# A change to a kernel

A Trainium2 kernel in raw Bass. Each change is traced through the code before it is run; then its result is given, and at the end why.

## The inputs

From the reference program:

~~~python
D_MODEL = 1024
BATCH = 1
SEQ = 256
DEPTH = 2
DA_HEADS = 4
DA_HEAD_DIM = 64
DA_WIDTH = DA_HEADS * 2 * DA_HEAD_DIM
CONV_CH = 512
CONV_WIDTH = 31
SB_HEADS = 8
SB_HEAD_DIM = 64
SB_WIDTH = SB_HEADS * SB_HEAD_DIM
N_BRANCH = 3
Q_BLOCK = 128
ROPE_THETA = 10000.0
MAX_POS_OFFSET = 1024
EPS = 1e-6
NEG_INF = -1e30
IN_SIZES = (DA_WIDTH, DA_WIDTH, DA_WIDTH, 2 * CONV_CH, SB_WIDTH, SB_WIDTH, SB_WIDTH, N_BRANCH * D_MODEL)
IN_COLS = sum(IN_SIZES)
IN_SPLITS = tuple(int(v) for v in np.cumsum(IN_SIZES)[:-1])
N_EXPERTS = 64
TOP_K = 8
N_GROUPS = 8
TOPK_GROUPS = 4
EXPERT_FF = 256
SHARED_FF = 256
ROUTED_SCALE = 2.5
EXPERT_BLOCK = 128
CTX_LEN = 256
GRID_W = 64
N_EVEN = (DEPTH + 1) // 2
N_ODD = DEPTH // 2
M_HEADS = 4
M_HEAD_DIM = D_MODEL // M_HEADS
M_WIDTH = M_HEADS * M_HEAD_DIM
M_CHUNK = 128
M_CONV = 3
P_WINDOWS = (2, 4, 8, 16)
P_GROUPS = len(P_WINDOWS)
P_GROUP_DIM = D_MODEL // P_GROUPS
P_WIDTH = P_GROUPS * P_GROUP_DIM
AB_WIDTH = M_WIDTH + P_WIDTH
def setup_inputs(seed=0):
    out = dict(first_inputs(seed))
    for name, value in second_inputs(seed + 1).items():
        if name != "x":
            out[name + "_2"] = value
    return out
def setup_inputs(seed=0):
    import zlib
    import numpy as np
    out = dict(_drawn_inputs(seed))
    spreads = {}
    factors = {'norm_mix_g': 4.078,
     'qn_g': 5.141,
     'kn_g': 6.735,
     'lam_q1': 4.167,
     'lam_k1': 6.063,
     'subln_g': 4.576,
     'b_dw': 5.315,
     'conv_ln_g': 6.273,
     'conv_ln_b': 8.0,
     'b_proj_b': 5.381,
     'g_pre_2': 3.778,
     'g_post_2': 7.163,
     'ab_mnorm_2': 22.421,
     'ab_pool_scale_2': 8.0,
     'c_sink_2': 64.0,
     'lam_q2': 2.858}
    for name, (base, spread) in spreads.items():
        noise = np.random.default_rng([zlib.crc32(name.encode()), seed]).standard_normal(out[name].shape)
        drawn = base * np.exp(spread * noise) if base else spread * noise
        out[name] = __import__('jax').numpy.asarray(drawn.astype(out[name].dtype))
    for name, factor in factors.items():
        out[name] = (out[name] * factor).astype(out[name].dtype)
    return out
~~~

## The kernel

This version passes the check below. Parts that the changes do not touch are left out, as marked.

~~~python
import math
from contextlib import ExitStack
import numpy as np
import concourse.bass as bass
from concourse import mybir
F32 = mybir.dt.float32
I32 = mybir.dt.int32
U32 = mybir.dt.uint32
ALU = mybir.AluOpType
ACT = mybir.ActivationFunctionType
AX = mybir.AxisListType.X
P = 128
D = 1024
# ... lines 14 to 25 left out
LN_EXP = "natural_log_exp_and_others"
# ... lines 27 to 32 left out
PAUSE = "pause"
CONST_COLS = {}
def make_consts():
    p = np.arange(P)
    cols = []
# ... lines 38 to 63 left out
    before = np.where(p[:, None] < p[None, :], 0.0, NEG)
# ... lines 65 to 93 left out
class Signal:
    def __init__(self, sem, name, table, ps):
        self.sem, self.name, self.table, self.ps, self.n = sem, name, table, ps, 0
    def __call__(self, *key, ps=None):
        self.n += 1
        if key:
            assert key not in self.table, key
            self.table[key] = (self.sem, self.n)
            if ps is not None:
                self.ps[key] = ps
        return self.sem, 1
    def also(self, *key):
        assert key not in self.table, key
        self.table[key] = (self.sem, self.n)
    def all(self):
        return self.sem, self.n
class Kit:
    def __init__(self, nc, ctx, I, consts, out):
        self.nc, self.ctx, self.I, self.consts, self.out = nc, ctx, I, consts, out
        self.te, self.ac, self.ve, self.gp, self.sp = nc.tensor, nc.scalar, nc.vector, nc.gpsimd, nc.sync
        self.ev, self.ps = {}, {}
        self.pe = Signal(self.sem("matmul_done"), "pe", self.ev, self.ps)
        self.act = Signal(self.sem("act_done"), "act", self.ev, self.ps)
        self.dve = Signal(self.sem("dve_done"), "dve", self.ev, self.ps)
        self.pool = Signal(self.sem("pool_done"), "pool", self.ev, self.ps)
# ... lines 119 to 125 stand in the diff
        self.until = [() for _ in range(8)]
        self.rot, self.turn, self.te_seen = list(range(8)), 0, {}
        self.items, self.flat = [], {}
    def sem(self, name):
        return self.ctx.enter_context(self.nc.semaphore(name))
    def sb(self, name, shape):
        return self.ctx.enter_context(self.nc.sbuf_tensor(name, shape, F32))
    def bank(self, *until, only=None):
        if only is None:
            only = self.rot[self.turn % len(self.rot)]
            self.turn += 1
        for key in self.until[only]:
            sem, value = yield key
            if self.te_seen.get(sem.name, 0) < value:
                self.te.wait_ge(sem, value)
                self.te_seen[sem.name] = value
        self.until[only] = until
        return self.banks[only]
# ... lines 144 to 149 left out
        if self.over or (self.need is not None and self.need not in K.ev):
# ... lines 151 to 157 left out
def run(K, programs, lasting=()):
# ... lines 159 to 177 left out
    for _ in range(n):
        yield PAUSE
def meet(K, eng, own, name, wait=True):
    K.ev[("end", name, own.name)] = own.all()
    if wait:
        for other in ("pe", "act", "dve", "pool"):
            sem, value = yield ("end", name, other)
            if value > 0 and not (other == "pe" and own.name == "pe"):
                eng.wait_ge(sem, value)
def products(te, o, pairs, first=True, last=True, lax=False):
    for i, (l, r) in enumerate(pairs):
        ins = te.matmul(o, l, r, start=(first and i == 0), stop=(last and i == len(pairs) - 1), skip_group_check=lax)
    return ins
class Arena:
    def __init__(self, K, at=0):
        self.K, self.at = K, at
# ... lines 194 to 203 left out
def memory(K):
    nc, ctx = K.nc, K.ctx
    K.cst = K.sb("cst", [P, K.consts.shape[1]])
    K.ring_t = K.sb("ring", [P, UNITS * UNIT])
    K.xT = K.sb("xT", [P, 8, 512])
    K.hT = K.sb("hT", [P, 4096])
    K.par = K.sb("par", [P, 928])
    K.ar = K.sb("ar", [P, AR_COLS])
    K.banks = [ctx.enter_context(nc.psum_tensor(f"ps{i}", [P, 512], F32)) for i in range(8)]
    K.wdw = [K.sb(f"wdw{l}", [P, 124]) for l in range(LAYERS)]
    K.pmisc = K.sb("pmisc", [P, P])
    K.cosT, K.sinT = K.sb("cosT", [P, 256]), K.sb("sinT", [P, 256])
    K.landed = [K.sem(f"ring_landed{i}") for i in range(UNITS + 1)]
    K.mod_kept = [nc.dram_tensor(f"mod_kept{i}", (8, D), F32).ap() for i in range(4)]
    K.s_more = [[K.sem(f"more_landed{l}{i}") for i in range(2)] for l in range(LAYERS)]
    K.more = [[Signal(K.sem(f"more_{n}{l}"), n, K.ev, K.ps) for n in ("pe", "act", "dve")] for l in range(LAYERS)]
    K.h = K.hT[:, 0:2048].rearrange("p (k t) -> p k t", k=8)
    K.merged = K.hT[:, 2048:4096].rearrange("p (k t) -> p k t", k=8)
    K.ident, K.ones = C(K, "ident"), C(K, "ones")
    at = [0]
    def col(n):
# ... lines 225 to 228 left out
    K.craw = col(24).rearrange("p (c k) -> p c k", c=3)
    K.cact = col(24).rearrange("p (c k) -> p c k", c=3)
    K.bmod = [col(48).rearrange("p (j k) -> p j k", j=6) for _ in range(LAYERS)]
    K.bmod2 = [col(24).rearrange("p (j k) -> p j k", j=3) for _ in range(2)]
    K.gmix, K.gffn, K.gpre, K.gpost = [[col(8) for _ in range(2)] for _ in range(4)]
    K.brow = [col(64) for _ in range(LAYERS)]
    K.bgate, K.sink = col(4), col(16)
    K.mods = [col(48).rearrange("p (c j k) -> p c j k", c=1, j=6) for _ in range(LAYERS)]
    K.mods2 = [col(48).rearrange("p (c j k) -> p c j k", c=2, j=3) for _ in range(2)]
    K.neglam, K.sublnS = [[col(1) for _ in range(LAYERS)] for _ in range(2)]
    K.lams, K.lexp = col(4), col(4)
    K.amix, K.affn = [[col(8) for _ in range(LAYERS)] for _ in range(2)]
    K.sc2, K.gt2 = [[col(16).rearrange("p (s k) -> p s k", s=2) for _ in range(2)] for _ in range(2)]
    K.e_x, K.t_x = [[col(MORE) for _ in range(LAYERS)] for _ in range(2)]
    K.e_int = [col(MORE).bitcast(I32) for _ in range(LAYERS)]
    K.n_int = [col(1).bitcast(I32) for _ in range(LAYERS)]
def C(K, name):
    o, n = CONST_COLS[name]
    return K.cst[:, o:o + n]
def k_major(flat, n, k=8):
    return flat[:, 0:k * n].rearrange("p (k n) -> p k n", k=k)
def beside_x(e):
    return e % 4 == 1 and e < LAST_ASIDE
def ring_plan(K):
    I = K.I
    def cols(key, w, c0, n, units):
        src = w.rearrange("(p k) n -> p k n", k=8)[:, :, c0:c0 + n]
        K.plan(key, units, [(lambda f: k_major(f, n), src)])
# ... lines 257 to 260 left out
        src = w.rearrange("(k p) n -> p k n", k=8)[:, 4 * q:4 * q + 4, :]
        K.plan(key, 2, [(lambda f: k_major(f, D, 4), src)])
    def rows(key, w, k, units):
        src = w.rearrange("(c p) n -> p c n", c=k)
# ... lines 265 to 319 left out
    K.plan(("ctx",), 1, [(lambda f: f.rearrange("p (i d) -> p i d", i=2), I["ctx_2"][0].rearrange("(i p) d -> p i d", p=P))])
    abw = I["ab_w_in_2"][0]
    cols(("gates",), abw, 7 * D, 16, 1)
    rows(("poolw",), I["ab_pool_w_2"][0].rearrange("g c d -> (g c) d"), 8, 1)
    for g in range(4):
        cols(("pin", g), abw, 5 * D + g * 256, 256, 1)
        cols(("pgate", g), abw, 6 * D + g * 256, 256, 1)
    for h in range(4):
        for n, b in (("q", 0), ("k", 1), ("v", 2), ("o", 3), ("z", 4)):
            cols((n, h), abw, b * D + h * 256, 256, 1)
# ... lines 330 to 336 stand in the diff
    pos, live = 0, []
    K.loads = []
    for key, units, parts, place in K.items:
        if place:
            K.flat[key] = place[0]
            K.loads.append((key, place[1], [(dst(place[0]), src) for dst, src in parts]))
# ... lines 343 to 346 left out
        K.flat[key] = K.ring_t[:, pos * UNIT:(pos + units) * UNIT]
        K.loads.append((key, [("used", *x[2]) for x in under], [(dst(K.flat[key]), src) for dst, src in parts]))
        pos += units
def sp_program(K):
# ... lines 351 to 354 left out
    sp.dma_start(K.gmix[0], by_feature(K.I["norm_mix_g"][0])).then_inc(K.s_part, 16)
    counts = [0] * len(landed)
    for n, (key, under, parts) in enumerate(K.loads):
# ... lines 358 to 362 left out
        for dst, src in parts:
            sp.dma_start(dst, src).then_inc(landed[k], 16)
# ... lines 365 to 374 left out
    arena = Arena(K, 10360)
    K.rows, K.lamrow, K.posi = arena(3, P), arena(8, 64), arena(256)
    K.posf, K.ang, K.rn, K.wrap = [arena(256) for _ in range(4)]
    K.rt0 = arena(2, 1024)
    K.xin = K.hT[:, 0:2048].rearrange("p (i d) -> p i d", i=2)
    I = K.I
    K.misc, at = [], 0
    K.misc_rows = []
# ... lines 383 to 400 left out
    K.n_rows = at
    K.PM = {k: K.pmisc[:, o:o + n] for k, o, n in K.misc}
def act_params(K):
    ac, I = K.ac, K.I
    for q, v in enumerate((I["c"][0], I["c_ctx_2"], I["c_2"][0])):
        ac.dma_start(K.craw[:, q, :], by_feature(v)).then_inc(K.s_c, 16)
def by_feature(v):
    return v.rearrange("(p k) -> p k", k=8)
def pool_params(K):
    I = K.I
    K.gp.wait_ge(*(yield ("ring", "mod", 0, 1, 1)))
    def load(dst, src, slow=False):
        K.gp.dma_start(dst, src, allow_slow_non_contiguous=slow).then_inc(K.s_par, 16)
# ... lines 414 to 417 left out
    for dst, src in K.misc_rows:
# ... lines 419 to 430 left out
        for dst, n in ((K.gpre, "g_pre_2"), (K.gpost, "g_post_2")):
# ... lines 432 to 440 left out
def pe_mod_rows(K, name, l, j, col, only=None):
    te = K.te
# ... lines 443 to 456 left out
    te, rows = K.te, pe_mod_rows(K, "mod", 0, j, first_cond(K))
# ... lines 458 to 462 left out
        ins = te.matmul(b[:, 4 * k:4 * k + 4], K.rt0[:, j, k::8], K.ident[:, 0::32], start=True, stop=True)
# ... lines 464 to 489 left out
def pe_mod_later(K, l, n0, n1, bank=None):
    for name, q, j in later_parts(l)[n0:n1]:
        col = first_cond(K) if name == "mod" else (lambda kk: K.cact2[:, kk, :])
        yield from pe_mod_rows(K, name, q, j, col, only=bank)
def act_mod_later(K, l, n0, n1):
    first = len(early_parts(l))
    for n in range(n0, n1):
        yield from act_mod_row(K, l, first + n)
def pool_mods(K, l, n0, n1):
    gp, parts = K.gp, early_parts(l) + later_parts(l)
    for n in range(n0, min(n1, len(parts))):
        key = parts[n]
        r = 4 if key[0] == "mod" else 8
        kept, col = K.mod_kept[n % 4], K.mcol[n]
# ... lines 504 to 513 left out
    ve = K.ve
# ... lines 515 to 517 left out
def dve_mod_part(K, l, key):
    name, q, j = key
    col = K.mcol[(early_parts(l) + later_parts(l)).index(key)]
# ... lines 521 to 529 left out
        for k0 in (0, 4):
# ... lines 531 to 536 left out
        for k0 in (0, 4):
# ... lines 538 to 547 left out
    te = K.te
# ... lines 549 to 556 left out
    ac = K.ac
# ... lines 558 to 572 left out
    te = K.te
# ... lines 574 to 582 left out
    ac = K.ac
# ... lines 584 to 592 left out
    ve, own = K.ve, K.dve.all
# ... lines 594 to 636 left out
def act_norm_sum(K, tag, c0, n, sq, r, before, table=True):
    ac = K.ac
# ... lines 639 to 647 left out
    ac.activation(r, r, ACT.Exp, scale=-0.5).then_inc(*K.act("rstd", tag))
def act_norm_shift(K, tag, n, h, shift):
    for k in range(8):
        for s in range(n // 256):
            seg = slice(s * 256, (s + 1) * 256)
            K.ac.wait_ge(*(yield ("normed", tag, k, s)))
            K.ac.activation(h[:, k, seg], h[:, k, seg], ACT.Identity,
                            bias=shift[s][:, k:k + 1]).then_inc(*K.act("h", tag, k, s))
def act_norm(K, tag, c0, n, h, shift, sq, r, before, table=True):
    yield from act_norm_sum(K, tag, c0, n, sq, r, before, table)
    yield from act_norm_shift(K, tag, n, h, shift)
def pe_norm(K, tag, n, sq):
    b = yield from K.bank(("rstd", tag))
    for k in range(8):
        if k % 2 == 0:
            K.te.wait_ge(*(yield ("sq", tag, k)))
        ins = K.te.matmul(b[:, 0:n], K.ones, sq[:, k, :], start=(k == 0), stop=(k == 7))
    ins.then_inc(*K.pe("norm_sum", tag, ps=b))
def dve_norm(K, tag, c0, n, h, scale, r):
    ve = K.ve
    ve.wait_ge(*(yield ("rstd", tag)))
    for k in range(8):
        for s in range(n // 256):
            seg = slice(s * 256, (s + 1) * 256)
            ve.scalar_tensor_tensor(h[:, k, seg], K.xT[:, k, c0 + s * 256:c0 + (s + 1) * 256], scale[s][:, k:k + 1],
                                    r[:, seg], ALU.mult, ALU.mult).then_inc(*K.dve("normed", tag, k, s))
# ... lines 674 to 676 left out
    arena = Arena(K)
    K.sq8, K.r1 = arena(8, 256), arena(256)
    arena = Arena(K)
    K.qR, K.kR = arena(4, 256), arena(4, 256)
    K.va, K.vc = arena(2, 512), arena(2, 512)
    K.hpad, K.acc = arena(4, 286), arena(4, 256)
    K.qc, K.kc = K.merged[:, 0:4, :], K.merged[:, 4:8, :]
    keep = arena.at
    K.q_raw, K.q_sq, K.q_t1, K.q_r = [[arena(2, 256) for _ in range(2)] for _ in range(4)]
    arena = Arena(K, keep)
    K.oa, K.oc = arena(4, 256), arena(4, 256)
    K.diff = [dict(s=arena(2, 256), a=arena(256), st=arena(8), at=arena(3, P), o=arena(256)) for _ in range(2)]
    K.stick_z, K.stick_e = [[arena(384) for _ in range(2)] for _ in range(2)]
    K.lnm, K.lnr = arena(256), arena(256)
    K.rt1 = [arena(1024) for _ in range(2)]
    K.mcol = [arena(8, 8) for _ in range(6)]
    room = arena(256)
    K.mcol += [room[:, n * 64:(n + 1) * 64].rearrange("p (a b) -> p a b", a=8) for n in range(4)]
    K.cact2 = room.rearrange("p (a b) -> p a b", a=8)
    K.gate_a = K.xT[:, :, 0:256]
    K.ob = K.hpad[:, :, 0:256]
    arena = Arena(K)
    K.f_y, K.sg = [arena(256) for _ in range(3)], arena(8, 256)
# ... lines 700 to 776 left out
def act_projections(K, l):
# ... lines 778 to 803 left out
    for it in range(4):
        gain = K.PM["qn_g" if it < 2 else "kn_g", l]
# ... lines 806 to 1578 left out
def choose(K, dve, lists, x0, s):
# ... lines 1580 to 1583 left out
    for b in range(2):
# ... lines 1585 to 1587 left out
        for a, src in enumerate((posm, mk)):
# ... lines 1589 to 1592 left out
            dst = at[:, b, :] if a == 0 else K.more_tok_w[:, b, :, 1]
# ... lines 1594 to 1704 left out
def sp_more_first(K, l, n):
# ... lines 1706 to 1714 left out
    dst, name, k = ((a[:, 0, :], "w1", 8), (a[:, 1, :], "w3", 8), (b, "w2", 2))[m]
# ... lines 1716 to 1811 left out
def act_sum(K, l):
    for i in range(2):
        for q in range(2):
            K.ac.activation(K.y_s[:, i, q * 512:(q + 1) * 512], K.banks[2 * i + q][:, :],
                            ACT.Copy).then_inc(*K.act("y", l, i, q))
# ... lines 1817 to 1833 left out
def second_memory(K):
# ... lines 1835 to 1859 left out
    K.dm = [K.ym[:, 7, :].rearrange("p (j t) -> p j t", j=4),
            K.cst[:, causal:causal + 512].rearrange("p (j t) -> p j t", j=4)]
    rows, more = [arena(512) for _ in range(4)], K.cst[:, recip:recip + 768]
    K.Cd = [[(rows[0], 0), (rows[1], 0), (more[:, 0:256], 256), (more[:, 512:640], 384)],
# ... lines 1864 to 1870 stand in the diff
    K.at1 = [arena(256) for _ in range(2)]
# ... lines 1872 to 1880 stand in the diff
    for q in range(2):
        dve_scale(K, K.sc2[l][:, q, :], K.mods2[l][:, q, 1, :], K.gpre[l])
        K.ve.tensor_tensor(K.gt2[l][:, q, :], K.mods2[l][:, q, 2, :], K.gpost[l], ALU.mult).then_inc(*K.dve())
    K.dve.also("scales2", l)
    K.ve.wait_ge(*K.dve.all())
def pe_scan(K):
    te, h = K.te, K.h2
    w = K.flat["gates",][:, 0:128].rearrange("p (k n) -> p k n", k=8)
    b = yield from K.bank(("g16",))
    te.wait_ge(*(yield ("ring", "gates")))
    products(te, b[0:16, :], [(w[:, kk, :], h[:, kk, :]) for kk in range(8)]).then_inc(*K.pe("g16_ps", ps=b))
# ... lines 1892 to 1909 left out
def act_scan(K):
# ... lines 1911 to 1913 left out
    ac.activation(K.g16[0:16, :], K.ps["g16_ps",][0:16, :], ACT.Copy).then_inc(*K.act("g16"))
    yield PAUSE
    for t in range(4):
        ac.wait_ge(*(yield ("gate_rows_ps", t)))
        ac.activation(K.gates[0:4, t, :], K.ps["gate_rows_ps", t][0:4, :], ACT.Identity,
                      bias=K.bgate[0:4, t:t + 1]).then_inc(*K.act("gate_rows", t))
        yield PAUSE
    for d in range(2):
        if d == 1:
            ac.wait_ge(*(yield ("scan_turned", 0)))
        ac.wait_ge(*K.act.all())
        ac.activation(e, K.gates[0:4, 2 * d + 1, :], ACT.Abs).then_inc(*K.act())
        ac.wait_ge(*K.act.all())
        ac.activation(e, e, ACT.Exp, scale=-1.0).then_inc(*K.act())
        yield PAUSE
        ac.wait_ge(*K.act.all())
        ac.activation(e, e, ACT.Ln, bias=K.ones[0:4, 0:1]).then_inc(*K.act("log_f", d))
# ... lines 1931 to 2014 left out
def act_pools(K):
    ac = K.ac
    shift = [K.mods2[0][:, 0, 0, :], K.mods2[0][:, 1, 0, :]]
# ... lines 2018 to 2107 left out
def decayed(K, d, i, t0, t1):
    tile, first = K.Cd[d][i]
    return tile[:, t0 - first:t1 - first]
def pe_project(K, n, hd, c):
    w = k_major(K.flat[n, hd], 256)
    b = yield from K.bank(("m_conv", n, hd, c))
    if c == 0:
        K.te.wait_ge(*(yield ("ring", n, hd)))
# ... lines 2116 to 2119 left out
def pe_outer(K, hd):
    te, h = K.te, K.h2
    w = k_major(K.flat["o", hd], 256)
    te.wait_ge(*(yield ("ring", "o", hd)))
# ... lines 2124 to 2131 left out
    te.wait_ge(*(yield ("ring", "z", hd)))
    for c in range(2):
        b = yield from K.bank(("z_gate", hd, c), only=6 + c)
        for half in range(2):
            cols = slice(half * 256, half * 256 + 256)
            products(te, b[:, cols], [(w[:, kk, c * P:(c + 1) * P], h[:, kk, cols])
                                      for kk in range(8)]).then_inc(*K.pe("z_ps", hd, 2 * c + half, ps=b))
            yield PAUSE
    K.pe.also("used", "z", hd)
def pe_finish(K, hd):
    for c in range(2):
        b = yield from K.bank(("ym", hd, c))
        if c == 0:
            K.te.wait_ge(*(yield ("hs_normed", hd)))
# ... lines 2146 to 2155 stand in the diff
        if hd > 0:
            yield from pe_finish(K, hd - 1)
        for c in range(2):
            yield from pe_project(K, "k", hd, c)
        w = k_major(K.flat["v", hd], 256)
        te.wait_ge(*(yield ("ring", "v", hd)))
        for j in range(4):
            b = yield from K.bank(("v", hd, j))
            products(te, b[:, 0:256], [(h[:, kk, j * P:(j + 1) * P], w[:, kk, :])
                                       for kk in range(8)]).then_inc(*K.pe("v_ps", hd, j, ps=b))
        K.pe.also("used", "v", hd)
# ... lines 2167 to 2182 left out
        for d in range(2):
            for j in range(4):
# ... lines 2185 to 2195 left out
                products(te, b[:, 0:257], [(decayed(K, d, i, j * P, (j + 1) * P), K.vaug[:, i, :])
                                           for i in src]).then_inc(*K.pe("hs_ps", hd, d, j, ps=b))
        while (yield from step(outer)):
            pass
    yield from pe_about_pools(K)
    yield from pe_finish(K, 3)
# ... lines 2202 to 2207 stand in the diff
                ac.wait_ge(*(yield ("m_ps", n, hd, c)))
                if (n, c) == ("q", 0):
                    for key in (("upads_zero",), ("k_conv_done", hd - 1) if hd else ("upads_zero",)):
# ... lines 2211 to 2214 left out
                ac.activation(K.upad[:, :, 1:257], segments(K.ps["m_ps", n, hd, c][:, :]),
                              ACT.Copy).then_inc(*K.act("m_conv", n, hd, c))
        for j in range(4):
# ... lines 2218 to 2220 left out
            ac.activation(K.vaug[:, j, 0:256], K.ps["v_ps", hd, j][:, 0:256], ACT.Copy).then_inc(*K.act("v", hd, j))
        for d in range(2):
# ... lines 2223 to 2226 left out
            for i, rest in enumerate(taken(d)):
                bias = K.acol[:, i, d, hd:hd + 1]
                ac.activation(decayed(K, d, i, i * P, (i + 1) * P), K.dm[d][:, i, :], ACT.Exp, bias=bias).then_inc(*K.act())
                for r0, r1 in rest:
                    ac.activation(decayed(K, d, i, r0, r1), ps[:, r0:r1], ACT.Exp, bias=bias).then_inc(*K.act())
# ... lines 2232 to 2246 left out
        for j in range(4):
            ac.activation(K.oh[:, j, :], K.hs[:, j, :], ACT.Square,
                          accum_out=K.ss8[:, j:j + 1]).then_inc(*K.act("hs_sq", hd, j))
        ac.wait_ge(*(yield ("hs_inv", hd)))
        ac.activation(K.ss8[:, 4:8], K.ss8[:, 4:8], ACT.Sqrt).then_inc(*K.act("hs_rstd", hd))
def dve_finish(K, hd):
    for c in range(2):
        K.ve.wait_ge(*(yield ("hs_turned", hd, c)))
        K.ve.wait_ge(*(yield ("z_gate", hd, c)))
        K.ve.scalar_tensor_tensor(K.ym[:, 2 * hd + c, :], K.ps["hs_turned", hd, c][:, :],
                                  K.PM["mnorm"][:, 2 * hd + c:2 * hd + c + 1], K.zT[:, c, :], ALU.mult,
                                  ALU.mult).then_inc(*K.dve("ym", hd, c))
# ... lines 2259 to 2264 stand in the diff
        ve.wait_ge(*own())
        for n in ("q", "k"):
            for c in range(2):
# ... lines 2268 to 2292 left out
        for d in range(2):
            for j in range(4):
                st = K.stt[:, j, 2 * d:2 * d + 1]
                ve.wait_ge(*(yield ("den", hd, d, j)))
                ps = K.ps["hs_ps", hd, d, j]
                ve.tensor_tensor(st, st, K.ecol[:, j, d, hd:hd + 1], ALU.max).then_inc(*K.dve())
                ve.wait_ge(*own())
                ve.reciprocal(st, st).then_inc(*K.dve())
# ... lines 2301 to 2317 left out
    yield from dve_finish(K, 3)
def pool_heads(K):
    gp = K.gp
# ... lines 2321 to 2426 stand in the diff
                               for kk in range(8)]).then_inc(*K.pe("ak_ps", a, ps=b))
        yield from pe_swap(K, 7 + a)
    for j in range(4):
        b = yield from K.bank(("av", j))
        products(te, b[:, 0:256], [(h[:, kk, j * P:(j + 1) * P], w[:, kk, 256:512])
# ... lines 2432 to 2434 left out
    K.pe.also("used", "ckv")
def pe_swap(K, n):
    b = yield from K.bank(("a_sin", n))
    K.te.wait_ge(*(yield ("aq", n) if n < 8 else ("ak", n - 8)))
# ... lines 2439 to 2450 stand in the diff
    for a in range(2):
        ac.wait_ge(*(yield ("a_rope", 8 + a)))
        for u in range(2):
            for half in (0, 64):
                ac.activation(K.akd[half:half + 64, 2 * a + u, :], K.ak[u * 64:u * 64 + 64, a, :],
                              ACT.Copy).then_inc(*K.act())
    K.act.also("akd")
    for j in range(4):
        ac.wait_ge(*(yield ("av_ps", j)))
        ac.activation(K.av[:, j, :], K.ps["av_ps", j][:, 0:256], ACT.Copy).then_inc(*K.act("av", j))
def turned_pairs(K):
# ... lines 2462 to 2472 stand in the diff
        ve.wait_ge(*(yield ("a_cos", n)))
        ve.tensor_tensor(dst, dst, t1, ALU.add).then_inc(*K.dve("a_rope", n))
def pool_attention_start(K):
    K.gp.wait_ge(K.s_late, 16)
    for n, dst in enumerate(turned_pairs(K)):
        K.gp.wait_ge(*(yield ("a_sw", n)))
        K.gp.tensor_tensor(dst, dst, C(K, "ax_cos"), ALU.mult).then_inc(*K.pool("a_cos", n))
def pe_gate_z(K):
    te, hx = K.te, K.h2[:, :, 256:512]
    w = k_major(K.flat["cz",], D)
    te.wait_ge(*(yield ("ring", "cz")))
    for ch in range(8):
        b = yield from K.bank(("az_raw", ch), only=6 + ch % 2)
        pairs = [(w[:, kk, ch * P:(ch + 1) * P], hx[:, kk, :]) for kk in range(8)]
        for n in range(0, 8, 2):
            ins = products(te, b[:, 0:256], pairs[n:n + 2], first=(n == 0), last=(n == 6))
            if n < 6:
                yield PAUSE
        ins.then_inc(*K.pe("az_ps", ch, ps=b))
# ... lines 2492 to 2504 stand in the diff
        yield from pause(3)
        ac.wait_ge(*(yield ("az_ps", ch)))
        if ch >= 2:
            ac.wait_ge(*(yield ("az", ch - 2)))
        ps = K.ps["az_ps", ch][:, 0:256]
# ... lines 2510 to 2522 stand in the diff
        e = K.at1[ch % 2]
        gp.wait_ge(*(yield ("az_raw", ch)))
# ... lines 2525 to 2533 left out
def pe_half(K, i, own_bank, bk):
    te, M = K.te, K.head[i]
    s, p, cols = M["s"], M["p"], slice(i * P, (i + 1) * P)
# ... lines 2537 to 2565 left out
def act_half(K, i):
    ac, M = K.ac, K.head[i]
    s, p, st = M["s"], M["p"], M["st"]
    for ch in range(8):
        yield from pause(3)
        ac.wait_ge(*(yield ("a_max", ch, i)))
        for u in range(2):
            if u == 0 and ch > 0:
                ac.wait_ge(*(yield ("a_turned", ch - 1, i, 1)))
            ac.activation(s[:, u, :], K.ps["a_qk", ch, i, u][:, :], ACT.Exp, bias=st[:, 1, u:u + 1], scale=0.125,
                          accum_out=st[:, 2, u:u + 1]).then_inc(*K.act("a_exp", ch, i, u))
# ... lines 2577 to 2590 left out
def dve_half(K, i):
    ve, own, M = K.ve, K.dve.all, K.head[i]
    s, st = M["s"], M["st"]
    band = C(K, "band")[:, i * P:(i + 1) * P]
    far = slice(256 + (1 - i) * P, 256 + (2 - i) * P)
    for ch in range(8):
# ... lines 2597 to 2620 left out
        cols = slice(i * P, (i + 1) * P)
# ... lines 2622 to 2644 left out
def pe_output(K, i, banks):
    w = k_major(K.flat["cout",], D)
    if i == 0:
        K.te.wait_ge(*(yield ("ring", "cout")))
# ... lines 2649 to 2654 left out
    if i == 1:
        K.pe.also("used", "cout")
def act_output(K, i):
    ac, an = K.ac, K.an[:, i, :]
    for q in range(2):
        ac.wait_ge(*(yield ("y_ps", i, q)))
        ac.activation(K.ay[:, i, q * 512:(q + 1) * 512], K.ps["y_ps", i, q][:, :], ACT.Square,
                      accum_out=an[:, q:q + 1]).then_inc(*K.act("y_sq", i, q))
    ac.wait_ge(*(yield ("y_sum", i)))
    ac.activation(an[:, 3:4], an[:, 2:3], ACT.Ln, bias=C(K, "eps"), scale=1.0 / D).then_inc(*K.act())
    ac.wait_ge(*K.act.all())
    ac.activation(an[:, 3:4], an[:, 3:4], ACT.Exp, scale=-0.5).then_inc(*K.act("y_rstd", i))
# ... lines 2667 to 2673 stand in the diff
    for q in range(2):
# ... lines 2675 to 2688 stand in the diff
        yield from act_output(K, i)
def dve_attention(K):
# ... lines 2691 to 2772 left out
def kernel(**inputs):
# ... lines 2774 to 2781 left out
    table = make_consts()
# ... lines 2783 to 2788 left out
~~~

## The check

Each version is built for the chip and then run in the instruction-level simulator with its race detector on. The run must end, and the outputs must be finite and agree with the reference within bounds. A version can fail by a data race, a semaphore race, a deadlock, NaN or inf, wrong values, a read of memory that it has not written, or a refusal by the build. The simulator fills memory that was never written with NaN and refuses most reads of bytes that still belong to an earlier tile.

## Change 1, to the kernel above

~~~diff
--- before.py
+++ after.py
@@ -119,7 +119,9 @@
         self.s_c, self.s_x = self.sem("cond_landed"), self.sem("x_landed")
         self.s_first, self.s_part = self.sem("first_consts_landed"), self.sem("first_params_landed")
         self.s_kept, self.s_col = self.sem("mod_rows_kept"), self.sem("mod_columns_landed")
-        self.s_gain, self.s_late = self.sem("gain_row_landed"), self.sem("late_consts_landed")
+        self.s_rows, self.s_late = self.sem("gain_rows_kept"), self.sem("late_consts_landed")
+        self.s_gains = [self.sem(f"gain_landed{i}") for i in range(3)]
+        self.s_tok = self.sem("ctx_by_tokens_landed")
         self.s_par, self.s_out = self.sem("params_landed"), self.sem("out_written")
         self.n_par = self.n_kept = 0
         self.n_gather = [0, 0]
@@ -330,7 +332,8 @@
     for j in (1, 0):
         rows(("about", j), I["ab_w_out_2"][0, j * D:(j + 1) * D, :], 8, 4)
     cw = I["c_w_in_2"][0]
-    cols(("cq",), cw, 0, D, 4)
+    for j in range(4):
+        cols(("cq", j), cw, j * 256, 256, 1)
     cols(("ckv",), cw, D, 512, 2)
     cols(("cz",), cw, D + 512, D, 4)
     rows(("cout",), I["c_w_out_2"][0], 8, 4)
@@ -1864,7 +1867,11 @@
             [(rows[2], 0), (rows[3], 0), (more[:, 640:768], 256), (more[:, 256:512], 256)]]
     K.stt, K.ss8 = arena(4, 4), arena(8)
     arena = Arena(K, after_y)
-    K.pn_sq, K.pn_r = [arena(512) for _ in range(2)], arena(512)
+    K.ab_gain, _, K.h_tok = arena(2, 1024), arena(512), [arena(1024) for _ in range(2)]
+    K.ab_add, K.ab_sq = arena(1024), arena(1024)
+    K.ab_st = arena(4, 8)
+    flat = K.xT.rearrange("p k t -> p (k t)")
+    K.x_tok, K.ctx_tok = [flat[:, n:n + 2048].rearrange("p (i d) -> p i d", i=2) for n in (0, 2048)]
     arena = Arena(K)
     K.aq, K.az, K.ao = arena(8, 256), arena(8, 256), arena(8, 256)
     K.ak, K.av, K.akd = arena(2, 512), arena(4, 256), arena(4, 512)
@@ -1872,9 +1879,8 @@
     K.head = [dict(s=arena(2, 512), p=arena(2, 4, P), st=arena(8, 2)) for _ in range(2)]
     K.neg_sink = arena(16)
     K.gain, K.an = arena(2, 512), arena(2, 4)
-    K.gain_row = K.nc.dram_tensor("gain_row", (1, D), F32).ap()
+    K.gain_row = K.nc.dram_tensor("gain_row", (3, D), F32).ap()
     K.ay = K.hT[:, 0:2048].rearrange("p (i d) -> p i d", i=2)
-    K.xo = K.hT[:, 2048:4096].rearrange("p (i d) -> p i d", i=2)
 def segments(a):
     return a.rearrange("p (s t) -> p s t", s=2)
 def dve_scales2(K, l):
@@ -2146,10 +2152,25 @@
         for j in range(4):
             ins = K.te.transpose(b[:, j * P:(j + 1) * P], K.hs[:, j, c * P:(c + 1) * P], K.ident)
         ins.then_inc(*K.pe("hs_turned", hd, c, ps=b))
+def pe_tokens(K):
+    for i in range(2):
+        for k0 in (0, 4):
+            b = yield from K.bank(("x_tok", i, k0), only=4 + 2 * i + k0 // 4)
+            for k in range(k0, k0 + 4):
+                ins = K.te.transpose(b[:, (k - k0) * P:(k - k0 + 1) * P], K.xT[:, k, 256 + i * P:256 + (i + 1) * P], K.ident)
+            ins.then_inc(*K.pe("x_back", i, k0, ps=b))
+def act_tokens(K):
+    K.ac.wait_ge(*(yield ("x_back", 1, 4)))
+    for i in range(2):
+        for k0 in (0, 4):
+            dst = K.x_tok[:, i, :].rearrange("p (d k) -> p k d", k=8)[:, k0:k0 + 4, :]
+            K.ac.activation(dst, K.ps["x_back", i, k0][:, :].rearrange("p (k t) -> p k t", k=4),
+                            ACT.Copy).then_inc(*K.act("x_tok", i, k0))
 def pe_heads(K):
     te, h = K.te, K.h2
     yield from meet(K, te, K.pe, "pools")
     K.rot, K.turn = [0, 1, 2, 3], 0
+    yield from pe_tokens(K)
     for hd in range(4):
         for c in range(2):
             yield from pe_project(K, "q", hd, c)
@@ -2202,6 +2223,7 @@
 def act_heads(K):
     ac = K.ac
     yield from meet(K, ac, K.act, "pools")
+    yield from act_tokens(K)
     for hd in range(4):
         for n in ("q", "k"):
             for c in range(2):
@@ -2259,6 +2281,7 @@
 def dve_heads(K):
     ve, own, cv = K.ve, K.dve.all, K.PM["conv"]
     yield from meet(K, ve, K.dve, "pools")
+    dve_scales2(K, 1)
     for hd in range(4):
         if hd > 0:
             yield from dve_finish(K, hd - 1)
@@ -2321,106 +2344,163 @@
     yield from meet(K, gp, K.pool, "pools")
     gp.memset(K.upad, 0.0).then_inc(*K.pool("upads_zero"))
     gp.memset(K.vaug[:, :, 256:257], 1.0).then_inc(*K.pool("v_ones"))
-def pe_project_norm(K, tag, n, pairs, sq, begun=()):
-    te = K.te
-    b = yield from K.bank(("pn_rstd", tag), only=7)
-    tot = b
-    K.rot, K.turn = list(range(7)), 0
-    for k in range(8):
-        if k < len(begun):
-            b = begun[k]
-            ins = products(te, b[:, 0:n], pairs(k)[8:], first=False, lax=True)
-        else:
-            b = yield from K.bank(("pn_y", tag, k))
-            ins = products(te, b[:, 0:n], pairs(k))
-        ins.then_inc(*K.pe("pn_ps", tag, k, ps=b))
-        if k > 0:
-            te.wait_ge(*(yield ("pn_sq", tag, k - 1)))
-            te.matmul(tot[:, 0:n], K.ones, sq[(k - 1) % 2], start=(k == 1), stop=False,
-                      skip_group_check=True).then_inc(*K.pe("pn_add", tag, k - 1))
-    te.wait_ge(*(yield ("pn_sq", tag, 7)))
-    te.matmul(tot[:, 0:n], K.ones, sq[1], start=False, stop=True,
-              skip_group_check=True).then_inc(*K.pe("pn_add", tag, 7, ps=tot))
-    K.rot, K.turn = list(range(8)), 0
-def act_project_norm(K, tag, n, gains, y, sq, r):
-    ac = K.ac
-    ac.preload_act_table_set(LN_EXP)
-    for k in range(8):
-        ac.wait_ge(*(yield ("pn_ps", tag, k)))
-        if k >= 2:
-            ac.wait_ge(*(yield ("pn_add", tag, k - 2)))
-        ps = K.ps["pn_ps", tag, k]
-        ac.activation(sq[k % 2], ps[:, 0:n], ACT.Square).then_inc(*K.act("pn_sq", tag, k))
-        for q, g in enumerate(gains):
-            seg = slice(q * 256, (q + 1) * 256)
-            ins = ac.activation(y[:, k, seg], ps[:, seg], ACT.Copy, scale=g[:, k:k + 1])
-            ins.then_inc(*K.act())
-        K.act.also("pn_y", tag, k)
-    ac.wait_ge(*(yield ("pn_add", tag, 7)))
-    ac.activation(r, K.ps["pn_add", tag, 7][:, 0:n], ACT.Ln, bias=C(K, "eps"), scale=1.0 / D).then_inc(*K.act())
-    ac.wait_ge(*K.act.all())
-    ac.activation(r, r, ACT.Exp, scale=-0.5).then_inc(*K.act("pn_rstd", tag))
-def dve_project_norm(K, tag, y, r):
-    K.ve.wait_ge(*(yield ("pn_rstd", tag)))
-    for k in range(8):
-        K.ve.tensor_tensor(y[:, k, :], y[:, k, :], r, ALU.mult).then_inc(*K.dve("pn_scaled", tag, k))
-def pool_project_norm(K, tag, c0, n, y):
-    for k in range(8):
-        xs = K.xT[:, k, c0:c0 + n]
-        K.gp.wait_ge(*(yield ("pn_scaled", tag, k)))
-        K.gp.tensor_tensor(xs, xs, y[:, k, :], ALU.add).then_inc(*K.pool("pn_x", tag, k))
-def about_pairs(K, k):
-    w = [k_major(K.flat["about", j], D) for j in range(2)]
-    return ([(w[1][:, c, k::8], K.yp[:, c, :]) for c in range(8)]
-            + [(w[0][:, c, k::8], K.ym[:, c, :]) for c in range(8)])
+    gp.wait_ge(*(yield ("x_back", 1, 4)))
+    gp.dma_start(K.ctx_tok, K.I["ctx_2"][0].rearrange("(i p) d -> p i d", p=P)).then_inc(K.s_tok, 16)
+    gp.wait_ge(*(yield ("scales2", 1)))
+    for n, col in enumerate((K.gt2[0][:, 0, :], K.gt2[0][:, 1, :], K.gt2[1][:, 1, :])):
+        gp.dma_start(by_feature(K.gain_row[n]), col).then_inc(K.s_rows, 16)
+def of_about(t):
+    c = (2, 3, 0, 1)[t] * P
+    return slice(c, c + P)
+def pe_about_half(K, t, j):
+    y, w = (K.ym, K.yp)[j], k_major(K.flat["about", j], D)
+    for q in range(2):
+        if j == 1:
+            b = yield from K.bank(("ab_sq", t, q), ("ab_scaled", t, q), only=(4, 6, 0, 2)[t] + q)
+            K.ps["ab_ps", t, q] = b
+        b = K.ps["ab_ps", t, q]
+        ins = products(K.te, b[:, :], [(y[:, c, of_about(t)], w[:, c, q * 512:(q + 1) * 512]) for c in range(8)],
+                       first=(j == 1), last=(j == 0), lax=True)
+        ins.then_inc(*K.pe(("ab_ps", "ab_begun")[j], t, q))
 def pe_about_pools(K):
     K.te.wait_ge(*(yield ("ring", "about", 1)))
-    K.about_begun = []
-    for k in range(2):
-        b = yield from K.bank(("pn_y", "about", k), only=4 + k)
-        products(K.te, b[:, :], about_pairs(K, k)[:8], last=False, lax=True)
-        K.about_begun.append(b)
+    yield from pe_about_half(K, 0, 1)
+def pe_next_h(K, s, only=(None,) * 4):
+    for n in range(4):
+        b = yield from K.bank(("h", ("second", 1), 2 * n, s), ("h", ("second", 1), 2 * n + 1, s), only=only[n])
+        for u in range(2):
+            K.te.wait_ge(*(yield ("h_tok", 2 * (1 - s) + u)))
+        for k in (2 * n, 2 * n + 1):
+            for u in range(2):
+                c = (k % 2) * 256 + u * P
+                ins = K.te.transpose(b[:, c:c + P], K.h_tok[u][:, k::8], K.ident)
+        ins.then_inc(*K.pe("h_turned2", s, n, ps=b))
 def pe_about(K):
-    yield from meet(K, K.te, K.pe, "heads")
-    K.te.wait_ge(*(yield ("ring", "about", 0)))
-    yield from pe_project_norm(K, "about", 512, lambda k: about_pairs(K, k), K.pn_sq, K.about_begun)
-    for j in range(2):
-        K.pe.also("used", "about", j)
+    te = K.te
+    yield from meet(K, te, K.pe, "heads")
+    te.wait_ge(*(yield ("ring", "about", 0)))
+    yield from pe_about_half(K, 0, 0)
+    for t in range(1, 4):
+        yield from pe_about_half(K, t, 1)
+        if t == 2:
+            yield from pe_next_h(K, 1, (4, 5, 6, 7))
+        if t == 3:
+            K.pe.also("used", "about", 1)
+        yield from pe_about_half(K, t, 0)
+    K.pe.also("used", "about", 0)
+    K.rot, K.turn = list(range(8)), 0
+def act_about_norm(K, t):
+    ac, st = K.ac, K.ab_st[:, t, :]
+    for q in range(2):
+        ac.wait_ge(*(yield ("ab_ps", t, q)))
+        ac.activation(K.ab_sq[:, q * 512:(q + 1) * 512], K.ps["ab_ps", t, q][:, :], ACT.Square,
+                      accum_out=st[:, q:q + 1]).then_inc(*K.act("ab_sq", t, q))
+    ac.wait_ge(*(yield ("ab_sum", t)))
+    ac.activation(st[:, 3:4], st[:, 2:3], ACT.Ln, bias=C(K, "eps"), scale=1.0 / D).then_inc(*K.act())
+    ac.wait_ge(*K.act.all())
+    ac.activation(st[:, 3:4], st[:, 3:4], ACT.Exp, scale=-0.5).then_inc(*K.act("ab_rstd", t))
+def act_next_norm(K, t):
+    ac, st = K.ac, K.ab_st[:, t, :]
+    for q in range(2):
+        ac.wait_ge(*(yield ("ab_new", t, q)))
+    ac.wait_ge(*K.act.all())
+    ac.activation(K.ab_sq, tokens_of(K, t), ACT.Square, accum_out=st[:, 4:5]).then_inc(*K.act())
+    ac.wait_ge(*K.act.all())
+    ac.activation(st[:, 5:6], st[:, 4:5], ACT.Ln, bias=C(K, "eps"), scale=1.0 / D).then_inc(*K.act())
+    ac.wait_ge(*K.act.all())
+    ac.activation(st[:, 5:6], st[:, 5:6], ACT.Exp, scale=-0.5).then_inc(*K.act("next_rstd", t))
+def tokens_of(K, t):
+    return K.x_tok[:, t, :] if t < 2 else K.ctx_tok[:, t - 2, :]
+def act_next_h(K, s):
+    for n in (0, 2):
+        K.ac.wait_ge(*(yield ("h_turned2", s, n)))
+        for k in (2 * n, 2 * n + 1):
+            src = K.ps["h_turned2", s, n][:, (k % 2) * 256:(k % 2) * 256 + 256]
+            K.ac.activation(K.h2[:, k, s * 256:(s + 1) * 256], src, ACT.Identity, bias=K.mods2[1][:, s, 0, k:k + 1],
+                            scale=K.sc2[1][:, s, k:k + 1]).then_inc(*K.act("h", ("second", 1), k, s))
+def dve_next_h(K, s):
+    for n in (1, 3):
+        K.ve.wait_ge(*(yield ("h_turned2", s, n)))
+        for k in (2 * n, 2 * n + 1):
+            src = K.ps["h_turned2", s, n][:, (k % 2) * 256:(k % 2) * 256 + 256]
+            K.ve.tensor_scalar(K.h2[:, k, s * 256:(s + 1) * 256], src, K.sc2[1][:, s, k:k + 1], K.mods2[1][:, s, 0, k:k + 1],
+                               ALU.mult, ALU.add).then_inc(*K.dve("h", ("second", 1), k, s))
 def act_about(K):
     yield from meet(K, K.ac, K.act, "heads")
-    K.ac.wait_ge(*(yield ("scales2", 1)))
-    yield from act_project_norm(K, "about", 512, [K.gt2[0][:, 0, :], K.gt2[0][:, 1, :]], K.h2, K.pn_sq, K.pn_r)
+    K.ac.preload_act_table_set(LN_EXP)
+    for t in range(2):
+        yield from act_about_norm(K, t)
+        yield from act_next_norm(K, t)
+    yield from act_next_h(K, 1)
+    yield from act_about_norm(K, 2)
+    yield from act_next_norm(K, 2)
+    yield from act_about_norm(K, 3)
+def dve_about_norm(K, t):
+    ve, st = K.ve, K.ab_st[:, t, :]
+    s = 1 if t < 2 else 0
+    ve.wait_ge(*(yield ("ab_sq", t, 1)))
+    ve.tensor_tensor(st[:, 2:3], st[:, 0:1], st[:, 1:2], ALU.add).then_inc(*K.dve("ab_sum", t))
+    if t % 2 == 0:
+        ve.wait_ge(K.s_gains[s], 16)
+    ve.wait_ge(*(yield ("ab_rstd", t)))
+    for q in range(2):
+        cols = slice(q * 512, (q + 1) * 512)
+        if t > 0:
+            ve.wait_ge(*(yield ("ab_new", t - 1, q)))
+        ve.scalar_tensor_tensor(K.ab_add[:, cols], K.ps["ab_ps", t, q][:, :], st[:, 3:4], K.ab_gain[:, s, cols], ALU.mult,
+                                ALU.mult).then_inc(*K.dve("ab_scaled", t, q))
+def dve_next_norm(K, t):
+    ve, st = K.ve, K.ab_st[:, t, :]
+    ve.wait_ge(*(yield ("next_rstd", t)))
+    if t == 2:
+        ve.wait_ge(*(yield ("h_turned2", 1, 3)))
+    ve.tensor_scalar(K.h_tok[t % 2], tokens_of(K, t), st[:, 5:6], None, ALU.mult).then_inc(*K.dve("h_tok", t))
 def dve_about(K):
     yield from meet(K, K.ve, K.dve, "heads")
-    dve_scales2(K, 1)
-    yield from dve_project_norm(K, "about", K.h2, K.pn_r)
+    for t in range(2):
+        yield from dve_about_norm(K, t)
+        yield from dve_next_norm(K, t)
+    yield from dve_next_h(K, 1)
+    yield from dve_about_norm(K, 2)
+    yield from dve_next_norm(K, 2)
+    yield from dve_about_norm(K, 3)
 def pool_about(K):
     gp = K.gp
     yield from meet(K, gp, K.pool, "heads")
-    gp.wait_ge(*(yield ("scales2", 1)))
-    gp.dma_start(by_feature(K.gain_row[0]), K.gt2[1][:, 1, :]).then_inc(K.s_gain, 16)
-    gp.wait_ge(K.s_gain, 16)
-    gp.dma_start(K.gain.rearrange("p q d -> p (q d)"), K.gain_row[0].partition_broadcast(P)).then_inc(K.s_gain, 16)
-    yield from pool_project_norm(K, "about", 0, 512, K.h2)
+    gp.wait_ge(K.s_rows, 48)
+    for n, dst in ((1, K.ab_gain[:, 1, :]), (0, K.ab_gain[:, 0, :]), (2, K.gain.rearrange("p q d -> p (q d)"))):
+        gp.dma_start(dst, K.gain_row[n].partition_broadcast(P)).then_inc(K.s_gains[n], 16)
+    for t in range(4):
+        if t == 2:
+            gp.wait_ge(K.s_tok, 16)
+        for q in range(2):
+            cols = slice(q * 512, (q + 1) * 512)
+            x = tokens_of(K, t)[:, cols]
+            gp.wait_ge(*(yield ("ab_scaled", t, q)))
+            gp.tensor_tensor(x, x, K.ab_add[:, cols], ALU.add).then_inc(*K.pool("ab_new", t, q))
 def pe_attention_start(K):
     te, h = K.te, K.h2
     hx = h[:, :, 256:512]
-    yield from pe_norm(K, ("second", 1), 512, K.sq8b)
-    w = k_major(K.flat["cq",], D)
-    te.wait_ge(*(yield ("ring", "cq")))
     for n in range(8):
+        w = k_major(K.flat["cq", n // 2], 256)
         b = yield from K.bank(("aq", n))
+        if n % 2 == 0:
+            te.wait_ge(*(yield ("ring", "cq", n // 2)))
         for kk in range(8):
             if n == 0:
                 te.wait_ge(*(yield ("h", ("second", 1), kk, 1)))
-            ins = te.matmul(b[:, 0:256], w[:, kk, n * P:(n + 1) * P], hx[:, kk, :], start=(kk == 0), stop=(kk == 7))
+            ins = te.matmul(b[:, 0:256], w[:, kk, (n % 2) * P:(n % 2 + 1) * P], hx[:, kk, :], start=(kk == 0), stop=(kk == 7))
         ins.then_inc(*K.pe("aq_ps", n, ps=b))
-        if n == 7:
-            K.pe.also("used", "cq")
+        if n % 2 == 1:
+            K.pe.also("used", "cq", n // 2)
         if n > 0:
             yield from pe_swap(K, n - 1)
+        if n == 5:
+            yield from pe_next_h(K, 0)
     w = k_major(K.flat["ckv",], 512)
     te.wait_ge(*(yield ("ring", "ckv")))
+    for kk in range(8):
+        te.wait_ge(*(yield ("h", ("second", 1), kk, 0)))
     for a in range(2):
         b = yield from K.bank(("ak", a))
         products(te, b[:, :], [(w[:, kk, a * P:(a + 1) * P], h[:, kk, :])
@@ -2439,12 +2519,13 @@
     K.te.matmul(b[:, 0:256], C(K, "swap_pair"), turned_pairs(K)[n], start=True, stop=True).then_inc(*K.pe("a_sw", n, ps=b))
 def act_attention_start(K):
     ac = K.ac
-    shift = [K.mods2[1][:, 0, 0, :], K.mods2[1][:, 1, 0, :]]
-    yield from act_norm(K, ("second", 1), 0, 512, K.h2, shift, K.sq8b, K.r1b,
-                        lambda k: (("pn_x", "about", k), ("pn_x", "about", k + 1)), table=False)
     for n in range(8):
         ac.wait_ge(*(yield ("aq_ps", n)))
         ac.activation(K.aq[:, n, :], K.ps["aq_ps", n][:, 0:256], ACT.Copy).then_inc(*K.act("aq", n))
+        if n == 1:
+            yield from act_next_norm(K, 3)
+        if n == 5:
+            yield from act_next_h(K, 0)
     for a in range(2):
         ac.wait_ge(*(yield ("ak_ps", a)))
         ac.activation(K.ak[:, a, :], K.ps["ak_ps", a][:, :], ACT.Copy).then_inc(*K.act("ak", a))
@@ -2462,11 +2543,12 @@
     return [K.aq[:, n, :] for n in range(8)] + [K.ak[:, a, 256:512] for a in range(2)]
 def dve_attention_start(K):
     ve = K.ve
-    for k in range(8):
-        ve.wait_ge(*(yield ("pn_x", "about", k)))
-    yield from dve_norm(K, ("second", 1), 0, 512, K.h2, [K.sc2[1][:, 0, :], K.sc2[1][:, 1, :]], K.r1b)
     for n, dst in enumerate(turned_pairs(K)):
         t1 = K.at1[n % 2]
+        if n == 2:
+            yield from dve_next_norm(K, 3)
+        if n == 5:
+            yield from dve_next_h(K, 0)
         ve.wait_ge(*(yield ("a_sw", n)))
         ve.tensor_tensor(t1, K.ps["a_sw", n][:, 0:256], C(K, "ax_sin"), ALU.mult).then_inc(*K.dve("a_sin", n))
         ve.wait_ge(*K.dve.all())
@@ -2492,13 +2574,6 @@
         if ch == 7:
             K.pe.also("used", "cz")
         yield PAUSE
-    for i in range(2):
-        for k0 in (0, 4):
-            b = yield from K.bank(("xo", i, k0), only=6 + k0 // 4)
-            for k in range(k0, k0 + 4):
-                ins = te.transpose(b[:, (k - k0) * P:(k - k0 + 1) * P], K.xT[:, k, 256 + i * P:256 + (i + 1) * P], K.ident)
-            ins.then_inc(*K.pe("x_back", i, k0, ps=b))
-            yield PAUSE
 def act_gate_z(K):
     ac = K.ac
     for ch in range(8):
@@ -2510,13 +2585,6 @@
         ac.activation(K.at1[ch % 2], ps, ACT.Exp, scale=-1.0).then_inc(*K.act())
         ac.activation(K.az[:, ch, :], ps, ACT.Copy).then_inc(*K.act("az_raw", ch))
         yield PAUSE
-    for i in range(2):
-        for k0 in (0, 4):
-            ac.wait_ge(*(yield ("x_back", i, k0)))
-            dst = K.xo[:, i, :].rearrange("p (d k) -> p k d", k=8)[:, k0:k0 + 4, :]
-            ac.activation(dst, K.ps["x_back", i, k0][:, :].rearrange("p (k t) -> p k t", k=4),
-                          ACT.Copy).then_inc(*K.act("xo", i, k0))
-            yield PAUSE
 def pool_gate_z(K):
     gp = K.gp
     for ch in range(8):
@@ -2667,7 +2735,7 @@
 def dve_output(K, i):
     ve, an = K.ve, K.an[:, i, :]
     if i == 0:
-        ve.wait_ge(K.s_gain, 32)
+        ve.wait_ge(K.s_gains[2], 16)
     ve.wait_ge(*(yield ("y_sq", i, 1)))
     ve.tensor_tensor(an[:, 2:3], an[:, 0:1], an[:, 1:2], ALU.add).then_inc(*K.dve("y_sum", i))
     ve.wait_ge(*(yield ("y_rstd", i)))
@@ -2675,14 +2743,13 @@
         ve.scalar_tensor_tensor(K.ay[:, i, q * 512:(q + 1) * 512], K.ps["y_ps", i, q][:, :], an[:, 3:4], K.gain[:, q, :],
                                 ALU.mult, ALU.mult).then_inc(*K.dve("y", i, q))
     y = K.ay[:, i, 512:1024]
-    ve.wait_ge(*(yield ("xo", i, 4)))
+    ve.wait_ge(*(yield ("ab_new", i, 1)))
     ve.wait_ge(*K.dve.all())
-    ve.tensor_tensor(y, y, K.xo[:, i, 512:1024], ALU.add).then_inc(*K.dve("out", i, 1))
+    ve.tensor_tensor(y, y, K.x_tok[:, i, 512:1024], ALU.add).then_inc(*K.dve("out", i, 1))
 def pool_output(K, i):
     y = K.ay[:, i, 0:512]
-    K.gp.wait_ge(*(yield ("xo", i, 4)))
     K.gp.wait_ge(*(yield ("y", i, 0)))
-    K.gp.tensor_tensor(y, y, K.xo[:, i, 0:512], ALU.add).then_inc(*K.pool("out", i, 0))
+    K.gp.tensor_tensor(y, y, K.x_tok[:, i, 0:512], ALU.add).then_inc(*K.pool("out", i, 0))
 def act_attention(K):
     yield from heads_side_by_side(act_half(K, 0), act_half(K, 1), act_gate_z(K), pause(0))
     for i in range(2):
~~~

### Trace

1. The diff, hunk by hunk.
- Semaphores: `s_gain` becomes `s_rows`, three `s_gains`, and `s_tok`.
- Ring: one 4-unit `cq` becomes four 1-unit `("cq", j)`.
- Arena after `after_y`: `pn_*` become `ab_gain`, a 512 hole, `h_tok`, `ab_add`, `ab_sq`, `ab_st`. `x_tok` and `ctx_tok` alias `xT`. `gain_row` has 3 rows and `xo` is gone.
- Heads: `pe_tokens`/`act_tokens` on banks 4-7, `dve_scales2(K, 1)` earlier, and Pool DMAs of ctx and three gain rows.
- About: the projection goes token-major on banks 4,5 / 6,7 / 0,1 / 2,3, with norm, residual add, next norm and transposes back.
- Attention start: the feature-major norm is removed, `cq` is read per quarter, and the ctx half of `h2` is interleaved.
- gate_z: the `xo` transposes and copies are removed.
- Output: `s_gains[2]`, `ab_new` and `x_tok` replace `s_gain` and `xo`.

2. Does `x_tok` overwrite `xT` while it is read? `x_tok` is flat columns 0:2048, that is `xT[:, 0:4, :]`. ACT waits for `("x_back", 1, 4)`, the last of four PE groups, and the Trainium skill (TensorE page) states that MATMULs complete in program order. The ctx DMA into `xT[:, 4:8, :]` also waits for it. Earlier readers on other engines are covered by `meet(..., "pools")`, which waits on all four engine counts. Closed.

3. Feature order. `xT[p, k]` is feature 8p+k. `act_tokens` writes through `"p (d k) -> p k d"`, so column 8d+k gets it. `h_tok[u][:, k::8]` takes 8d+k back to partition d, block k. The weights `w[:, c, q*512:(q+1)*512]` give natural columns. The gain rows go through `by_feature(K.gain_row[n])`, natural order too. ctx is loaded with natural columns. All agree.

4. Token order. `of_about` gives t=0: 256:384, t=1: 384:512, t=2: 0:128, t=3: 128:256. `tokens_of` gives `x_tok[0]`, `x_tok[1]`, `ctx_tok[0]`, `ctx_tok[1]`. In `pe_next_h`, s=1 waits for `h_tok` 0,1 and s=0 for 2,3, writing columns (k%2)*256+u*128. DVE uses gain s=1 for t<2, which is `gt2[0][:, 1, :]`, row 1, semaphore `s_gains[1]`. Row 0 goes with s=0, and row 2 with `K.gain`. Correct.

5. Arena overlap. The attention arena from 0: aq/az/ao end at 6144, ak 7168, av 8192, akd 10240, at1 10752, heads 2*2064 end at 14880, neg_sink 14896, gain 15920. `after_y` is in an omitted line; two 8x512 tensors would put it at 8192. Then `ab_gain` ends at 10240, the hole is exactly at1, `h_tok` ends at 12800, `ab_add` 13824, `ab_sq` 14848, `ab_st` 14880. The end meets neg_sink exactly, and `gain` stays clear of all. The old arena plan already reached 15928, so no growth follows on that reading.

6. Is `ab_gain` overwritten by `akd` early? `akd` waits for `a_rope` 8+a, which DVE emits after `dve_about`, where t=3 last reads the gain. Do `aq` writes hit `ym`/`yp`? ACT waits for `aq_ps`, later in PE order than `pe_about_half(K, 3, 0)`. The head tiles over `h_tok` follow `h_turned2(0, ·)`; those over `ab_add` follow DVE's wait on `next_rstd` 3, itself after `ab_new` 3. Closed.

7. PSUM. Bank 4 (t=0, q=0) opens with j=1, `first=True`, in heads; `pe_finish` then rotates over 0..3 only; j=0 adds with `first=False`. ACT squares, then DVE reads after `ab_rstd`, so no two engines share the bank. `pe_next_h(K, 1, (4,5,6,7))` waits through `until` for `ab_sq` and `ab_scaled` of t=0 and t=1. ACT then reads banks 4,6 and DVE reads 5,7. Distinct banks.

8. Deadlock in about. PE issues half(0,0), half(1,1), half(1,0), half(2,1), then needs `h_tok` 0,1. DVE's first two rounds need `ab_ps` 0 and 1, ACT's rstd values and Pool's `ab_new`, none dependent on t=2. ACT and DVE then take `next_h(1)`, whose transposes PE issues before half(2,0). Round 2 needs half(2,0), next. `dve_next_norm(2)` waits for `h_turned2(1, 3)`, already produced. No cycle.

9. Deadlock in attention start. Banks: aq0→0, aq1→1, swap0→2, aq2→3, swap1→4, aq3→5, swap2→6, aq4→7, swap3→0, aq5→1, swap4→2, then `pe_next_h(K, 0)` on 3,4,5,6. These need aq2, a_sin1, aq3, a_sin2. DVE at n=2 first runs `dve_next_norm(K, 3)`, fed by ACT after aq1 and by Pool's `ab_new` 3. DVE reaches `next_h(0)` only at n=5, after a_sin 0..4. ACT reaches it after aq5, whose matmul precedes the transposes. swap5 takes bank 0, needing a_sin3. aq7 takes bank 1, needing aq5. Both come before the blocking points. The chain moves.

10. Are all `h` halves waited for? s=1 for every kk at n=0; s=0 for every kk before `ak`. n=0,2 are published by ACT (k 0,1,4,5), n=1,3 by DVE (k 2,3,6,7). Complete, with no duplicate key.

11. Buffer reuse. `ab_add` is rewritten only after `("ab_new", t - 1, q)`. `h_tok[0]` for t=2 waits for the last transposes of s=1, and `h_tok[1]` for t=3 comes later on DVE. `ab_sq`: each `act_next_norm` begins with `K.act.all()` and waits on its Square before Ln, so the next round's Squares follow finished writes. Accumulator columns are read by DVE after `ab_sq(t, 1)`, an increment of the same ACT semaphore after q=0's.

12. DMA semaphores. `s_rows` gets 3*16 and the wait is 48, the full total, before the DRAM rows are read. The skill's DMA page warns that in-flight DMAs sharing a semaphore make intermediate values ambiguous; 48 is not intermediate. Each gain has its own semaphore. `s_tok` is waited on by Pool at t=2, and ACT and DVE touch `ctx_tok` only after `ab_new(2, ·)`.

13. `dve_scales2(K, 1)` moved before heads: is `mods2[1]` final? Its writers are in omitted lines. `mcol` lies in the earlier layers' arena, which suggests they have finished. The printed lines show nothing later writing it. `sc2`/`gt2` reach ACT through `meet("heads")` and Pool through `("scales2", 1)`.

14. Ring. `cols(("cq", j), cw, j * 256, 256, 1)` matches other 256-column, one-unit items. PE waits `("ring", "cq", n // 2)` at even n, reads `(n % 2) * P`, and publishes `used` at odd n. Use order equals plan order; both `about` items get `used`. The placement code is omitted but general over units.

15. Output. Pool dropped the `xo` wait and reads `x_tok`, which it wrote itself. `("y", i, 0)` comes from DVE, which earlier waited on `next_rstd` of t=0 and t=1, after those `ab_new`. So the Pool read is ordered by semaphore. DVE waits for `("ab_new", i, 1)`. Operands are legal: Pool touches only SBUF, and each DVE op has at most one PSUM tensor.

16. `K.xT.rearrange(...)` acts on the tensor rather than a slice; the tensor-level form is usual. All new reads have writers under their names. The riskiest access is the reuse of `xT` by `x_tok` and the ctx DMA, closed by the `("x_back", 1, 4)` waits; next the `h2` ctx half, closed by the kk waits before `ak`. The remaining doubt is in omitted lines: `after_y` and `mods2[1]`. The forecast is a pass.

Verdict before the run: it passes the check (chance of passing: 83 in 100).

### Result

The version passed the check. It also gave the right result on a Trainium2 chip.

## Why change 1 passed

A near version failed with a data race:

~~~text
RaceCondition: Single-core race (core 0)
WRITE(ring) without proper synchronization with prior op READ(ring) which is PE instruction #5726, but this WRITE is only synchronized with PE instructions through #5725. The current op is SDMA packets on HWDGE queue of SP (qSPDynamicHW) engines 0,1,2,3,4,5,6,7,8,9,10,11,12,13,14,15 (#515 on engine 0).
Prior Instruction I-20471 :  PE Matmult out=[dt.float32@ps2_set:[[512, 128], [1, 512]]] in=[dt.float32@ring_set+8192:[[22528, 128], [1, 512]], dt.float32@ar_set+128:[[15976, 128], [1, 128]]] start_tensor_calc=True stop_tensor_calc=False tile_size=(128, 128) tile_position=(0, 0) 
[cut]
~~~

From that version to this one:

~~~diff
--- before.py
+++ after.py
@@ -1868,5 +1868,5 @@
     K.stt, K.ss8 = arena(4, 4), arena(8)
     arena = Arena(K, after_y)
-    K.ab_gain, K.h_tok = arena(2, 1024), [arena(1024) for _ in range(2)]
+    K.ab_gain, _, K.h_tok = arena(2, 1024), arena(512), [arena(1024) for _ in range(2)]
     K.ab_add, K.ab_sq = arena(1024), arena(1024)
     K.ab_st = arena(4, 8)
@@ -2362,6 +2362,5 @@
         ins = products(K.te, b[:, :], [(y[:, c, of_about(t)], w[:, c, q * 512:(q + 1) * 512]) for c in range(8)],
                        first=(j == 1), last=(j == 0), lax=True)
-        if j == 0:
-            ins.then_inc(*K.pe("ab_ps", t, q))
+        ins.then_inc(*K.pe(("ab_ps", "ab_begun")[j], t, q))
 def pe_about_pools(K):
     K.te.wait_ge(*(yield ("ring", "about", 1)))
~~~

The place that could most easily have broken is the release of ring weights. `K.pe.also("used", "about", 1)` increments nothing; `also` stores the current PE count, `(self.sem, self.n)`. The SP refill that waits on that key is therefore ordered only after the last PE instruction that carried an increment. In `pe_about` the key is recorded after `pe_about_half(K, 3, 1)`. `ins.then_inc(*K.pe(("ab_ps", "ab_begun")[j], t, q))` gives both column halves of that call an increment, so the count covers their sixteen matmuls.

The near version incremented only under `if j == 0:`. Its `also` then took the count from `pe_about_half(K, 2, 0)`. The message names a Matmult reading `ring`, writing `ps2`, with start True and stop False. That is t=3, q=0, j=1: `(4, 6, 0, 2)[3] + 0` is bank 2, and input offset 128 equals `of_about(3)`. It is #5726, while the SP write is synchronized only through #5725. The rule comes from `Signal.also` and the message.

The near diff also adds the 512-column hole. On the step-5 layout, whose `after_y` is in a left-out line, `h_tok[0]` would otherwise cover `K.at1`. DVE writes that at n=0, before `pe_next_h(K, 0)` reads the tile. That fault alone was not run.

The trace in hindsight. The forecast was right. Its reasons were incomplete: step 14 closed the ring with "both `about` items get `used`" and never asked which increment `also` records, although that is what separates this version from the near one. Step 5 did note that the hole falls exactly on `at1`, and 10240 to 10752 recounts correctly. Step 5 rested on an assumed `after_y`, step 13 on unseen writers of `mods2[1]`, step 14 on left-out placement code, and step 16 on a guess about tensor-level `rearrange`. The simulator pass settles that the build accepts that `rearrange` and that no checked race arose from those doubts; the chip run gave the right result.

To carry over. When a change splits an accumulation into passes and releases a weight buffer after one pass with a call that only records the signal's current count, check that the last matmul reading that buffer, or a later matmul, carries an increment before the count is recorded.
